# A change to a kernel

A Trainium2 kernel in Tile for eight cores. Each change is traced through the code before it is run; then its result is given, and at the end why.

## The inputs

From the reference program:

~~~python
D_MODEL = 2048
BATCH = 1
SEQ = 512
DEPTH = 1
RET_HEADS = 8
RET_QK_DIM = 128
RET_V_DIM = 128
RET_QK_WIDTH = RET_HEADS * RET_QK_DIM
RET_WIDTH = RET_HEADS * RET_V_DIM
CONV_WIDTH = D_MODEL // 2
CONV_GROUPS = 8
CONV_K = 3
CHUNK = 128
N_BRANCH = 2
ROPE_BASE = 10000.0
EPS = 1e-6
COL_SIZES = (RET_QK_WIDTH, RET_QK_WIDTH, RET_WIDTH, RET_WIDTH,
             CONV_WIDTH, CONV_WIDTH, CONV_WIDTH, CONV_WIDTH,
             N_BRANCH * D_MODEL)
COL_SPLITS = tuple(int(c) for c in np.cumsum(COL_SIZES)[:-1])
IN_COLS = int(sum(COL_SIZES))
BRANCH_WIDTH = RET_WIDTH
kernel_name = "hybrid_retention_shortconv_gated_block"
_drawn_inputs = setup_float32
def setup_float32(seed: int = 0) -> dict:
    key = jax.random.key(0)
    ks = jax.random.split(key, 12)
    f32 = jnp.float32
    x = jax.random.normal(ks[0], (BATCH, SEQ, D_MODEL), f32)
    norm_gain = 1.0 + 0.02 * jax.random.normal(ks[1], (DEPTH, D_MODEL), f32)
    w_in = jax.random.normal(ks[2], (DEPTH, D_MODEL, IN_COLS), f32) * D_MODEL ** -0.5
    base_logit = jnp.log(2.0 ** (5.0 + jnp.arange(RET_HEADS, dtype=f32)) - 1.0)
    decay_logit_fwd = base_logit[None] + 0.1 * jax.random.normal(ks[3], (DEPTH, RET_HEADS), f32)
    decay_logit_bwd = base_logit[None] + 0.1 * jax.random.normal(ks[4], (DEPTH, RET_HEADS), f32)
    ret_gn_gain = 1.0 + 0.02 * jax.random.normal(ks[5], (DEPTH, RET_WIDTH), f32)
    conv_w = jax.random.normal(ks[6], (DEPTH, CONV_K, CONV_WIDTH), f32) * CONV_K ** -0.5
    w_branch = jax.random.normal(ks[7], (DEPTH, N_BRANCH, BRANCH_WIDTH, D_MODEL), f32) * BRANCH_WIDTH ** -0.5
    w_out = jax.random.normal(ks[8], (DEPTH, D_MODEL, D_MODEL), f32) * D_MODEL ** -0.5
    final_gain = 1.0 + 0.02 * jax.random.normal(ks[9], (D_MODEL,), f32)
    return {"x": x, "norm_gain": norm_gain, "w_in": w_in,
            "decay_logit_fwd": decay_logit_fwd, "decay_logit_bwd": decay_logit_bwd,
            "ret_gn_gain": ret_gn_gain, "conv_w": conv_w, "w_branch": w_branch,
            "w_out": w_out, "final_gain": final_gain}
def setup_float32(seed=0):
    import zlib
    import numpy as np
    out = dict(_drawn_inputs(seed))
    spreads = {}
    factors = {'norm_gain': 3.16, 'ret_gn_gain': 8.0, 'final_gain': 2.784}
    for name, (base, spread) in spreads.items():
        noise = np.random.default_rng([zlib.crc32(name.encode()), seed]).standard_normal(out[name].shape)
        drawn = base * np.exp(spread * noise) if base else spread * noise
        out[name] = __import__('jax').numpy.asarray(drawn.astype(out[name].dtype))
    for name, factor in factors.items():
        out[name] = (out[name] * factor).astype(out[name].dtype)
    return out
def setup_inputs():
    return {k: jnp.asarray(v).astype(jnp.bfloat16) for k, v in setup_float32(0).items()}
~~~

## The kernel

This version passes the check below.

~~~python
import numpy as np
from concourse import bass, mybir
from concourse.masks import make_identity
F32 = mybir.dt.float32
BF16 = mybir.dt.bfloat16
ACT = mybir.ActivationFunctionType
OP = mybir.AluOpType
AX = mybir.AxisListType
ENG = mybir.EngineType
S = 512
D = 2048
NK = 16
EPS = 1e-6
SET_LN_EXP = "natural_log_exp_and_others"
SET_TANH = "exp_and_others"
LOCAL = [0, 1, 8, 9, 2, 10]
SHARED = [3, 4, 5, 6, 7, 11, 12, 13, 14, 15]
KORDER = LOCAL + SHARED
TA = 384
TB = S - TA
def input_shard_spec():
    return {}
def _rope_tables():
    pos = np.arange(S, dtype=np.float32)
    inv = (np.float32(10000.0) ** (-np.arange(0, 128, 2, dtype=np.float32) / 128)).astype(np.float32)
    ang = inv[:, None] * pos[None, :]
    cos, sin = np.cos(ang), np.sin(ang)
    return (
        np.concatenate([cos, cos], 0).astype(np.float32),
        np.concatenate([-sin, sin], 0).astype(np.float32),
    )
def kernel(tc, ins, outs):
    nc = tc.nc
    out = outs[0]
    pid = nc.partition_id()
    groups = [list(range(8))]
    x, w_in = ins["x"], ins["w_in"]
    cos_np, sin_np = _rope_tables()
    cos_d = nc.inline_tensor(cos_np, name="rope_cos")
    sin_d = nc.inline_tensor(sin_np, name="rope_sin")
    mm = nc.tensor.matmul
    act = nc.scalar.activation
    tt = nc.vector.tensor_tensor
    ts = nc.vector.tensor_scalar
    stt = nc.vector.scalar_tensor_tensor
    with (
        tc.sbuf_pool(name="big", bufs=1) as big,
        tc.sbuf_pool(name="wk", bufs=1) as wk,
        tc.psum_pool(name="ps", bufs=1) as ps,
    ):
        xs = [big.tile([128, 4, 256], BF16, name=f"xs{i}") for i in range(3)]
        rows = big.tile([128, 1024], BF16, name="rows")
        hL = {k: big.tile([128, S], BF16, name=f"hL{k}") for k in LOCAL}
        hs_own = big.tile([128, 10, 64], BF16, name="hs_own")
        hs_all = big.tile([128, 8, 10, 64], BF16, name="hs_all")
        rb_own = big.tile([128, 64], F32, name="rb_own")
        rb_all = big.tile([128, 8, 64], F32, name="rb_all")
        wA = [big.tile([128, 6, 128], BF16, name=f"wA{k}") for k in range(NK)]
        wB = [big.tile([128, 4, 2, 128], BF16, name=f"wB{k}") for k in range(4)]
        wm = [big.tile([128, 4, 2, 256], BF16, name=f"wm{k}", tag=f"wm{k}") for k in range(4)]
        wbr = [big.tile([128, 8, 256], BF16, name=f"wbr{i}") for i in range(2)]
        wo = big.tile([128, NK, 256], BF16, name="wo")
        br_all = [big.tile([128, 8, S], BF16, name=f"br_all{i}") for i in range(2)]
        mg_all = [big.tile([128, 8, 2, n], BF16, name=f"mg_all{i}") for i, n in enumerate((TA, TB))]
        fin_all = [big.tile([128, 8, 136], F32, name=f"fin_all{i}") for i in range(4)]
        xc = big.tile([128, 4, 256], BF16, name="xc")
        rb = rb_all[:].rearrange("p r t -> p (r t)")
        def b16(nm, n=S, tag=None):
            return wk.tile([128, n], BF16, name=nm, tag=tag or nm)
        def f32(nm, n=S, tag=None):
            return wk.tile([128, n], F32, name=nm, tag=tag or nm)
        bank_n = [0]
        def bank(i, dt=F32, n=S):
            bank_n[0] += 1
            return ps.tile([128, n], dt, name=f"b{i}_{bank_n[0]}", tag=f"b{i}")
        shared = [rb_all, hs_all, *br_all, *mg_all, *fin_all]
        with (
            tc.collective(replica_groups=groups, shared_outs=[t[:] for t in shared], sems=10) as cc,
            tc.manual_schedule(engines={ENG.PE, ENG.Activation, ENG.DVE, ENG.Pool, ENG.SP}),
        ):
            def bcast(i, dst, src, pattern):
                inc = cc.remote_dma_broadcast_einops(dst[:], src[:], remote_sem=cc.sems[i], repeat=pattern)
                cc.wait_inc(cc.sems[i], inc, acquire=[dst[:]])
            gsm = wk.tile([16, 128], BF16, name="gsm")
            csm = wk.tile([4, 128], BF16, name="csm")
            def load_strip(i, c0, eng):
                eng.dma_start(out=xs[i][:], in_=x[0, :, c0 : c0 + 256].rearrange("(b p) d -> p b d", p=128))
            def load_wA(k, eng):
                r = w_in[0, k * 128 : (k + 1) * 128, 0:8192].rearrange("p (j c) -> p j c", j=8)
                eng.dma_start(out=wA[k][:], in_=r[:, 0:6, bass.ds(pid * 128, 128)])
            def load_wB(q, eng):
                r = w_in[0, q * 512 : (q + 1) * 512, 0:8192].rearrange("(k p) (j c) -> p k j c", p=128, j=8)
                for g in range(2):
                    eng.dma_start(out=wB[q][:, :, g, :], in_=r[:, :, 6 + g, bass.ds(pid * 128, 128)])
            load_strip(0, 0, nc.sync)
            nc.scalar.dma_start(out=gsm[:], in_=ins["norm_gain"][0, :].rearrange("(k p) -> k p", p=128))
            load_strip(1, 1024, nc.sync)
            load_wA(0, nc.scalar)
            for h in range(2):
                nc.scalar.dma_start(
                    out=rows[h * 64 : (h + 1) * 64, :], in_=x[0, bass.ds(pid * 64, 64), h * 1024 : (h + 1) * 1024]
                )
            load_wA(1, nc.sync)
            load_wA(8, nc.sync)
            for h in range(2):
                nc.sync.dma_start(
                    out=xs[2][:, :, h * 128 : (h + 1) * 128],
                    in_=x[0, :, h * 1024 + 256 : h * 1024 + 384].rearrange("(b p) d -> p b d", p=128),
                )
            for k in (9, 2, 10):
                load_wA(k, nc.sync)
            ident = b16("ident", 128)
            make_identity(nc, ident[:])
            lgt = wk.tile([128, 2], BF16, name="lgt")
            for i, nm in enumerate(("decay_logit_fwd", "decay_logit_bwd")):
                nc.gpsimd.dma_start(out=lgt[:, i : i + 1], in_=ins[nm][0:1, bass.ds(pid, 1)].broadcast_to([128, 1]))
            nc.gpsimd.dma_start(out=csm[0:3, :], in_=ins["conv_w"][0, :, bass.ds(pid * 128, 128)])
            nc.gpsimd.dma_start(out=csm[3:4, :], in_=ins["ret_gn_gain"][:, bass.ds(pid * 128, 128)])
            onesf = f32("onesf", 128)
            nc.gpsimd.memset(onesf[:], 1.0)
            ones = b16("ones", 128)
            nc.gpsimd.memset(ones[:], 1.0)
            eps = f32("eps", 1)
            nc.gpsimd.memset(eps[:], EPS)
            ub = b16("ub", S + 2)
            nc.gpsimd.memset(ub[:, 0:1], 0.0)
            nc.gpsimd.memset(ub[:, S + 1 : S + 2], 0.0)
            diff = f32("diff", 896)
            nc.gpsimd.iota(diff[:], [[1, 896]], base=-384, channel_multiplier=-1, allow_small_or_imprecise_dtypes=True)
            nc.scalar.preload_act_table_set(SET_LN_EXP)
            i2 = f32("i2", 64)
            tt(i2[:], ident[:, 0:64], ident[:, 64:128], OP.add)
            perm = b16("perm", 128)
            nc.vector.tensor_copy(perm[:, 0:64], ident[:, 64:128])
            nc.vector.tensor_copy(perm[:, 64:128], ident[:, 0:64])
            accA = [bank(2 + i) for i in range(6)]
            gT = f32("gT", 16)
            cT = f32("cT", 4)
            def rhs_of(k, r0=0, r1=8):
                if k in hL:
                    return hL[k][:, r0 * 64 : r1 * 64]
                return hs_all[:, r0:r1, SHARED.index(k), :]
            def as_out(ap, k):
                return ap if k in hL else ap.rearrange("p (r t) -> p r t", t=64)
            def step_a(k):
                for i in range(6):
                    mm(
                        as_out(accA[i][:], k),
                        wA[k][:, i, :],
                        rhs_of(k),
                        start=k == KORDER[0],
                        stop=k == KORDER[-1],
                    )
            tpn = [0]
            def transp(k):
                si, off = {0: (0, 0), 1: (0, 128), 8: (1, 0), 9: (1, 128), 2: (2, 0), 10: (2, 128)}[k]
                tp = bank(tpn[0] % 2, BF16)
                tpn[0] += 1
                for b in range(4):
                    nc.tensor.transpose(tp[:, b * 128 : (b + 1) * 128], xs[si][:, b, off : off + 128], ident[:])
                ts(hL[k][:], tp[:], gT[:, k : k + 1], None, OP.mult)
            pt = bank(0, BF16, 16)
            nc.tensor.transpose(pt[:], gsm[:], ident[0:16, 0:16])
            tpn[0] += 1
            nc.vector.tensor_copy(gT[:], pt[:])
            transp(0)
            transp(1)
            step_a(0)
            sp = bank(tpn[0] % 2, BF16, 640)
            tpn[0] += 1
            for i in range(5):
                nc.tensor.transpose(sp[:, i * 128 : (i + 1) * 128], rows[:, (3 + i) * 128 : (4 + i) * 128], ident[:])
            spv = sp[:].rearrange("p (i h t) -> p i h t", i=5, h=2)
            for h in range(2):
                tt(
                    hs_own[:, h * 5 : (h + 1) * 5, :],
                    spv[:, :, h, :],
                    gT[:, h * 8 + 3 : h * 8 + 8].unsqueeze(2).broadcast_to([128, 5, 64]),
                    OP.mult,
                )
            bcast(0, hs_all, hs_own, "R p k t -> S p R k t")
            nc.gpsimd.memset(wA[3][0:1, 0, 0:2], 0.0)
            sqj = b16("sqj", 1024)
            ssq = f32("ssq", 1)
            act(sqj[:], rows[:], ACT.Square, accum_out=ssq[:])
            ssd = f32("ssd", 64)
            ts(ssd[:], i2[:], ssq[:], None, OP.mult)
            step_a(1)
            sb = bank(tpn[0] % 2, F32, 64)
            tpn[0] += 1
            mm(sb[:], onesf[:], ssd[:], start=True, stop=True)
            rbl = f32("rbl", 64)
            act(rbl[:], sb[:], ACT.Ln, scale=1.0 / D, bias=eps[:])
            act(rb_own[:], rbl[:], ACT.Exp, scale=-0.5)
            bcast(1, rb_all, rb_own, "R p t -> S p R t")
            transp(8)
            transp(9)
            step_a(8)
            transp(2)
            step_a(9)
            transp(10)
            step_a(2)
            step_a(10)
            pt2 = bank(tpn[0] % 2, BF16, 4)
            nc.tensor.transpose(pt2[:], csm[:], ident[0:4, 0:4])
            ts(cT[:], pt2[:], 0.5, None, OP.mult)
            cos, sin = f32("cos"), f32("sin")
            fgain = b16("fgain", 256)
            for k in SHARED[:6]:
                load_wA(k, nc.sync)
            nc.sync.dma_start(out=cos[:], in_=cos_d[:, :])
            nc.sync.dma_start(out=sin[:], in_=sin_d[:, :])
            for k in SHARED[6:]:
                load_wA(k, nc.sync)
            for q in range(4):
                load_wB(q, nc.sync)
            for q in range(4):
                r = w_in[0, q * 512 : (q + 1) * 512, 8192:12288].rearrange("(k p) (b d) -> p k b d", p=128, b=2)
                for b in range(2):
                    nc.sync.dma_start(out=wm[q][:, :, b, :], in_=r[:, :, b, bass.ds(pid * 256, 256)])
            for b in (1, 0):
                nc.sync.dma_start(
                    out=wbr[b][:],
                    in_=ins["w_branch"][0, b].rearrange("(k p) d -> p k d", p=128)[:, :, bass.ds(pid * 256, 256)],
                )
            nc.sync.dma_start(
                out=wo[:], in_=ins["w_out"][0].rearrange("(k p) d -> p k d", p=128)[:, :, bass.ds(pid * 256, 256)]
            )
            nc.sync.dma_start(
                out=xc[:], in_=x[0].rearrange("(b p) d -> p b d", p=128)[:, :, bass.ds(pid * 256, 256)]
            )
            nc.sync.dma_start(
                out=fgain[:], in_=ins["final_gain"][bass.ds(pid * 256, 256)].unsqueeze(0).broadcast_to([128, 256])
            )
            lgf = f32("lgf", 2)
            t_a = f32("t_a", 2)
            act(t_a[:], lgt[:], ACT.Abs)
            act(t_a[:], t_a[:], ACT.Exp, scale=-1.0)
            act(t_a[:], t_a[:], ACT.Ln, bias=1.0)
            ts(lgf[:], lgt[:], 0.0, None, OP.min)
            tt(lgf[:], lgf[:], t_a[:], OP.subtract)
            nlgb = f32("nlgb", 1)
            ts(nlgb[:], lgf[:, 1:2], -1.0, None, OP.mult)
            dec = f32("dec", 896)
            ts(dec[:], diff[:], 0.0, lgf[:, 0:1], OP.max, OP.mult)
            ts(diff[:], diff[:], 0.0, nlgb[:], OP.min, OP.mult)
            tt(dec[:], dec[:], diff[:], OP.add)
            act(dec[:], dec[:], ACT.Exp)
            ts(dec[:], dec[:], 128.0 ** -0.5, None, OP.mult)
            nc.scalar.preload_act_table_set(SET_TANH)
            rb2 = f32("rb2")
            tt(rb2[:], rb, rb, OP.mult)
            tt(cos[:], cos[:], rb, OP.mult)
            tt(sin[:], sin[:], rb, OP.mult)
            for k in SHARED:
                step_a(k)
            aq, ak, av, agr, acb, acc_c = accA
            qa, ka, tq, tk, vT = b16("qa"), b16("ka"), b16("tq"), b16("tk"), b16("vT")
            ccn, cbn, gcn, grn = b16("ccn"), b16("cbn"), b16("gcn"), b16("grn")
            act(ka[:], ak[:], ACT.Copy)
            tt(tk[:], ak[:], cos[:], OP.mult)
            act(qa[:], aq[:], ACT.Copy)
            tt(tq[:], aq[:], cos[:], OP.mult)
            tt(vT[:], av[:], rb, OP.mult)
            tt(grn[:], agr[:], rb, OP.mult)
            tgr = f32("tgr", tag="diff")
            act(tgr[:], grn[:], ACT.Tanh, scale=0.5)
            def step_b(acc, g, k0, k1):
                for n in range(k0, k1):
                    k = KORDER[n]
                    mm(as_out(acc[:], k), wB[k // 4][:, k % 4, g, :], rhs_of(k), start=n == 0, stop=n == NK - 1)
            acx = bank(0)
            step_b(acx, 0, 0, 9)
            rk = bank(1)
            mm(rk[:], perm[:], ka[:], start=True, stop=True)
            rq = bank(3)
            mm(rq[:], perm[:], qa[:], start=True, stop=True)
            kr, qr = b16("kr"), b16("qr")
            tt(kr[:], rk[:], sin[:], OP.mult)
            tt(kr[:], kr[:], tk[:], OP.add)
            tt(qr[:], rq[:], sin[:], OP.mult)
            tt(qr[:], qr[:], tq[:], OP.add)
            tt(ccn[:], acc_c[:], rb2[:], OP.mult)
            step_b(acx, 0, 9, NK)
            vp = bank(2, BF16)
            for b in range(4):
                nc.tensor.transpose(vp[:, b * 128 : (b + 1) * 128], vT[:, b * 128 : (b + 1) * 128], ident[:])
            vt = b16("vt")
            act(vt[:], vp[:], ACT.Copy)
            ats = []
            for jb in range(4):
                sc = bank([4, 1, 3, 2][jb])
                mm(sc[:], kr[:, jb * 128 : (jb + 1) * 128], qr[:], start=True, stop=True)
                at = b16(f"at{jb}", tag=["qa", "ka", "tq", "tk"][jb])
                tt(at[:], sc[:], dec[:, 384 - 128 * jb : 896 - 128 * jb], OP.mult)
                ats.append(at)
            gconv = bank(5)
            step_b(gconv, 1, 0, 9)
            ob = bank(4)
            for jb in range(4):
                mm(ob[:], vt[:, jb * 128 : (jb + 1) * 128], ats[jb][:], start=jb == 0, stop=jb == 3)
            step_b(gconv, 1, 9, NK)
            ms = bank(0)
            tt(ub[:, 1 : S + 1], acx[:], ccn[:], OP.mult)
            cv = f32("cv")
            act(cv[:], ub[:, 0:S], ACT.Copy, scale=cT[:, 0:1])
            stt(grn[:], tgr[:], 1.0, grn[:], OP.add, OP.mult)
            ts(grn[:], grn[:], cT[:, 3:4], None, OP.mult)
            osq = b16("osq")
            act(osq[:], ob[:], ACT.Square)
            og, bret = b16("og"), b16("bret")
            tt(og[:], ob[:], grn[:], OP.mult)
            stt(cv[:], ub[:, 1 : S + 1], cT[:, 1:2], cv[:], OP.mult, OP.add)
            stt(cv[:], ub[:, 2 : S + 2], cT[:, 2:3], cv[:], OP.mult, OP.add)
            tt(cbn[:], acb[:], rb, OP.mult)
            tt(cbn[:], cbn[:], cv[:], OP.mult)
            tgc = f32("tgc", tag="cv")
            tt(gcn[:], gconv[:], rb, OP.mult)
            act(tgc[:], gcn[:], ACT.Tanh, scale=0.5)
            nc.scalar.preload_act_table_set(SET_LN_EXP)
            mm(ms[:], ones[:], osq[:], start=True, stop=True)
            orr = f32("orr", tag="diff")
            act(orr[:], ms[:], ACT.Ln, scale=1.0 / 128, bias=eps[:])
            act(orr[:], orr[:], ACT.Exp, scale=-0.5)
            nc.scalar.preload_act_table_set(SET_TANH)
            stt(gcn[:], tgc[:], 1.0, gcn[:], OP.add, OP.mult)
            bconv = b16("bconv")
            tt(bconv[:], cbn[:], gcn[:], OP.mult)
            bcast(2, br_all[1], bconv, "R p f -> S p R f")
            tt(bret[:], og[:], orr[:], OP.mult)
            bcast(3, br_all[0], bret, "R p f -> S p R f")
            RNG = [(0, 6), (6, 8)]
            gates = {}
            def gate(h, dt, br, bk):
                r0, r1 = RNG[h]
                n = (r1 - r0) * 64
                acc = bank(bk, F32, n)
                for i, k in enumerate(KORDER):
                    mm(
                        as_out(acc[:], k),
                        wm[k // 4][:, k % 4, br, dt * 128 : (dt + 1) * 128],
                        rhs_of(k, r0, r1),
                        start=i == 0,
                        stop=i == NK - 1,
                    )
                gn = wk.tile([128, n], BF16, name=f"gn{h}{dt}{br}", tag=f"gn{h}")
                tt(gn[:], acc[:], rb[:, r0 * 64 : r1 * 64], OP.mult)
                gs = wk.tile([128, n], F32, name=f"gs{h}{dt}{br}")
                act(gs[:], gn[:], ACT.Tanh, scale=0.5)
                gates[h, dt, br] = gs
            def up(h, bks):
                r0, r1 = RNG[h]
                n = (r1 - r0) * 64
                mg = wk.tile([128, 2, n], BF16, name=f"mg{h}")
                us = {}
                for i, (br, dt) in enumerate([(1, 0), (1, 1), (0, 0), (0, 1)]):
                    acc = bank(bks[i], F32, n)
                    for k in range(8):
                        mm(
                            acc[:],
                            wbr[br][:, k, dt * 128 : (dt + 1) * 128],
                            br_all[br][:, k, r0 * 64 : r1 * 64],
                            start=k == 0,
                            stop=k == 7,
                        )
                    u = wk.tile([128, n], BF16, name=f"u{h}{br}{dt}")
                    stt(u[:], gates[h, dt, br][:], 1.0, acc[:], OP.add, OP.mult)
                    us[br, dt] = u
                    if br == 0:
                        tt(mg[:, dt, :], us[0, dt][:], us[1, dt][:], OP.add)
                bcast(4 + h, mg_all[h], mg, "R p t f -> S p R t f")
            def fin(t, bk):
                h, tl = (0, t) if t < 3 else (1, 0)
                acc = bank(bk, F32, 256)
                for k in range(NK):
                    mm(
                        acc[:],
                        mg_all[h][:, k // 2, k % 2, tl * 128 : (tl + 1) * 128],
                        wo[:, k, :],
                        start=k == 0,
                        stop=k == NK - 1,
                    )
                y = f32(f"y{t}", 256, tag=f"y{t % 2}")
                stt(y[:], acc[:], 0.5, xc[:, t, :], OP.mult, OP.add)
                pay = f32(f"pay{t}", 136)
                nc.gpsimd.memset(pay[:, 128:136], 0.0)
                sqy = b16(f"sqy{t}", 256)
                act(sqy[:], y[:], ACT.Square, accum_out=pay[:, 128:129])
                tt(pay[:, 0:128].bitcast(BF16), y[:], fgain[:], OP.mult)
                bcast(6 + t, fin_all[t], pay, "R p f -> S p R f")
            def store(t):
                ot = big.tile([128, 8, 256], BF16, name=f"ot{t}", tag=f"wm{t}")
                st = f32(f"st{t}", 1)
                nc.vector.tensor_reduce(
                    st[:], fin_all[t][:, :, 128:129].rearrange("p r o -> p (r o)"), axis=AX.X, op=OP.add
                )
                act(st[:], st[:], ACT.Ln, scale=1.0 / D, bias=eps[:])
                act(st[:], st[:], ACT.Exp, scale=-0.5)
                ts(ot[:], fin_all[t][:].bitcast(BF16)[:, :, 0:256], st[:], None, OP.mult)
                nc.sync.dma_start(
                    out=out[0, t * 128 : (t + 1) * 128, :].rearrange("p (r f) -> p r f", r=8), in_=ot[:]
                )
            gate(0, 0, 1, 1)
            gate(0, 1, 1, 2)
            gate(0, 0, 0, 3)
            gate(0, 1, 0, 5)
            up(0, [6, 7, 4, 0])
            gate(1, 0, 1, 0)
            gate(1, 1, 1, 1)
            gate(1, 0, 0, 2)
            gate(1, 1, 0, 3)
            nc.scalar.preload_act_table_set(SET_LN_EXP)
            up(1, [4, 5, 6, 7])
            fin(0, 0)
            fin(1, 1)
            fin(2, 2)
            store(0)
            fin(3, 3)
            store(1)
            store(2)
            store(3)
~~~

## The check

Each version is built for the chip and then run in the instruction-level simulator with its race detector on. The run must end, and the outputs must be finite and agree with the reference within bounds. A version can fail by a data race, a semaphore race, a deadlock, NaN or inf, wrong values, a read of memory that it has not written, or a refusal by the build. The simulator fills memory that was never written with NaN and refuses most reads of bytes that still belong to an earlier tile. Tile gives a tile its slot at its first write; tiles of one tag take their slots in the order in which the code first writes them, while other ready work may be reordered; a deadlock over slots is found when the kernel is built. The race detector takes semaphore waits and drains, with what follows from them, as order. Queue order serves between TensorE's matmuls and transposes, except in the row-tile case below; on another engine it does not order a compute instruction's write after an earlier compute instruction's read, whatever the distance. It also counts as data races, when nothing orders them, two engines on one PSUM bank and 32-partition quadrant, reads included; two matmuls from different row tiles of one tiling mode into one bank and quadrant; and two Pool instructions in which different Q7 cores both read or both write the same 16 partitions, the cores being counted from each operand's start partition. A wait on an engine's compute instruction covers its earlier compute instructions. Most reads of SBUF or PSUM bytes last written under another tensor's name are refused, padding included.

## Change 1, to the kernel above

~~~diff
--- before.py
+++ after.py
@@ -1,6 +1,8 @@
 import numpy as np
 from concourse import bass, mybir
+from concourse.libnrt import PhysicalAddress
 from concourse.masks import make_identity
+from concourse.replica_groups import get_dma_mask_from_physical, logical_to_physical_core_id
 F32 = mybir.dt.float32
 BF16 = mybir.dt.bfloat16
 ACT = mybir.ActivationFunctionType
@@ -81,6 +83,23 @@
             def bcast(i, dst, src, pattern):
                 inc = cc.remote_dma_broadcast_einops(dst[:], src[:], remote_sem=cc.sems[i], repeat=pattern)
                 cc.wait_inc(cc.sems[i], inc, acquire=[dst[:]])
+            def send_to_rank0(i, dst, src):
+                for arm in tc.SwitchCoreId([ENG.Pool], n=128):
+                    rank = arm.logical % 8
+                    to = logical_to_physical_core_id(arm.logical - rank, arm.node_id_4)
+                    pa = PhysicalAddress.from_phys(to)
+                    mask = get_dma_mask_from_physical(arm.pa.phys, to)
+                    use = sum(1 << e for e in [e for e in range(16) if mask >> e & 1][:8])
+                    cc.remote_dma(
+                        dst[:, rank, :],
+                        src[:],
+                        remote_sem=cc.sems[i],
+                        pid=pa.pnc,
+                        routing_id=pa.rid,
+                        dma_engine_mask=use,
+                    )
+                    if rank == 0:
+                        cc.wait_inc(cc.sems[i], 64, acquire=[dst[:]])
             gsm = wk.tile([16, 128], BF16, name="gsm")
             csm = wk.tile([4, 128], BF16, name="csm")
             def load_strip(i, c0, eng):
@@ -387,7 +406,7 @@
                 sqy = b16(f"sqy{t}", 256)
                 act(sqy[:], y[:], ACT.Square, accum_out=pay[:, 128:129])
                 tt(pay[:, 0:128].bitcast(BF16), y[:], fgain[:], OP.mult)
-                bcast(6 + t, fin_all[t], pay, "R p f -> S p R f")
+                send_to_rank0(6 + t, fin_all[t], pay)
             def store(t):
                 ot = big.tile([128, 8, 256], BF16, name=f"ot{t}", tag=f"wm{t}")
                 st = f32(f"st{t}", 1)
~~~

### Trace

1. The diff by hunk.
   - Imports: `PhysicalAddress`, `get_dma_mask_from_physical` and `logical_to_physical_core_id` are added.
   - New helper `send_to_rank0(i, dst, src)`: a Pool switch over core ids with 128 arms. Each arm computes a target core, an engine mask and one `cc.remote_dma` into `dst[:, rank, :]` with `cc.sems[i]`. Under `if rank == 0` there is a `cc.wait_inc` of 64 with `acquire=[dst[:]]`.
   - In `fin`: `bcast(6 + t, fin_all[t], pay, ...)` becomes `send_to_rank0(6 + t, fin_all[t], pay)`. This touches semaphores 6 to 9, `fin_all[0..3]` and `pay0..pay3`. No PSUM bank or pool tag changes.

2. Names and target. `arm.logical` runs over 0 to 127 and `rank = arm.logical % 8`. For arm 0, rank is 0 and `to` is the physical id of logical 0. For arm 5, rank is 5 and the target logical id is 5 - 5 = 0. For arm 13, rank is 5 and the target is 8. For arm 127, rank is 7 and the target is 120. So every arm addresses the first core of its own group of eight, which matches `groups = [list(range(8))]` when the kernel runs on cores 0 to 7. No arm addresses another group.

3. Shapes. `fin_all[t]` is `[128, 8, 136]` F32, so `dst[:, rank, :]` is `[128, 136]` F32, 544 bytes per partition at byte offset 544 * rank. For rank 0 that is 0 to 543, for rank 4 it is 2176 to 2719, and for rank 7 it is 3808 to 4351, which ends exactly at 8 * 544 = 4352. `src[:]` is `pay{t}`, `[128, 136]` F32. The shapes match, no cast occurs, and both sides are SBUF. The eight slices are disjoint, so the eight senders do not overwrite each other.

4. Is all of `pay` written before it is sent? `nc.gpsimd.memset(pay[:, 128:136], 0.0)` covers columns 128 to 135, the `act` with `accum_out=pay[:, 128:129]` rewrites column 128, and `tt(pay[:, 0:128].bitcast(BF16), ...)` fills columns 0 to 127 with 256 bf16 values. All 136 columns are written under the name `pay{t}`. Each `pay{t}` has its own tag, since `f32` uses the name as the tag, so no later tile takes its slot while a send is in flight. This closes.

5. Does 64 fit the increments? The mask keeps the first 8 set bits, `[:8]`. If at least 8 bits are set, one send uses 8 engines, and eight senders with one increment per engine give 8 * 8 = 64. The Trainium skill says that each participating engine's last descriptor posts a strongly ordered +1, and that only the full count means all data landed. On that reading 64 is the full total and cannot be met by a subset. How many bits the physical mask holds and how the remote form counts are not printed. Each `cc.sems[6 + t]` serves one `t` only: 6, 7, 8 and 9 for t = 0 to 3, inside `sems=10`. No different increment can meet the wait.

6. Could rank 0 deadlock? On rank 0 its own send precedes the wait in the same arm. Other ranks send without waiting on rank 0's later steps: `fin(1)` on rank 5 needs `mg_all`, which every rank still receives through `bcast(4 + h, ...)`. Hence each of the eight sends is reached, and the wait for t = 0 does not hold up any peer. No cycle appears in the printed lines.

7. Rank 0's reads. `store(t)` reduces `fin_all[t][:, :, 128:129]` and scales `fin_all[t][:].bitcast(BF16)[:, :, 0:256]`. On rank 0 all eight slices have landed after the wait with `acquire=[dst[:]]`, and the read follows that acquire. The reduce covers 8 sums per partition and `ts` covers 8 * 256 columns. Rank 0's result has the same content as before.

8. Who writes `fin_all[t]` on the other ranks? Before the change, `bcast` used the pattern `"R p f -> S p R f"`, which delivered each rank's `pay` to every rank, and every rank waited. After it, the arm for rank 5 issues one `remote_dma` whose destination is on rank 0, and skips the wait because `rank == 0` is false. Nothing in the arm writes rank 5's own `fin_all[t]`. The other lines that name `fin_all` are its allocation, the `shared` list and the reads in `store`. No memset covers it. So on ranks 1 to 7 all 4352 bytes per partition of each `fin_all[t]` have no writer.

9. Do those ranks read it? `store(0)`, `store(1)`, `store(2)` and `store(3)` stand outside any switch and run on every core. On rank 5, `nc.vector.tensor_reduce` reads `fin_all[0][:, :, 128:129]`, which still holds the NaN fill, so `st` is NaN. Then `Ln` and `Exp` pass it on, and `ts(ot[:], ...)` multiplies NaN bytes by NaN. The `dma_start` into `out[0, 0:128, :]` stores that on rank 5.

10. Might this count as another tile's bytes? `fin_all{i}` comes from the pool `big` with `bufs=1` and its own names, and no printed tile shares those tags. The bytes were therefore never written, rather than left over from an earlier tile. The symptom is the NaN fill, in `st` first and then in `ot`.

11. Could only rank 0's output be compared? The name of the helper suggests a design in which rank 0 alone holds the result. The check's text asks that outputs be finite, and which cores' outputs are collected is not printed. Even then the unguarded `store` computes NaN on seven cores along the way.

12. Weighing. The address, shape, semaphore count and rank 0 ordering close on the printed lines, apart from the engine count of the physical mask. The missing delivery to ranks 1 to 7 is certain on every schedule, and is met at the first `tensor_reduce` of `store(0)`. The forecast is NaN from unwritten memory. A report as a read of unwritten memory is the near alternative, and a pass is possible only if the non-zero cores are disregarded.

Verdict before the run: it produces NaN or inf (chance of passing: 25 in 100).

### Result

The version read memory that it had not written, or went out of bounds.

~~~text
concourse.bass_interp.WorkerFailure: Worker process crashed during simulation: 5 (exit code 1), 6 (exit code 1), 7 (exit code 1), 8 (exit code 1)
Worker 5 raised RuntimeError: Attempt to read data for sbuf tensor fin_all0_155 (id: 51) accessed memory that's uninitialized
(The other workers' errors are in this exception's `raised`, and on stderr.)
~~~

## Trying a fix

Steps 8 and 9 found this fault. Worker 5's message names `fin_all0_155`, the tile `fin_all[0]`. Its first reader is `tensor_reduce` in the unguarded `store(0)`, and only `arm.logical - rank` receives the payloads. The repair confines all four stores to rank 0.

~~~diff
--- before.py
+++ after.py
@@ -434,7 +434,6 @@
             fin(1, 1)
             fin(2, 2)
-            store(0)
             fin(3, 3)
-            store(1)
-            store(2)
-            store(3)
+            with tc.If(pid < 1):
+                for t in range(4):
+                    store(t)
~~~

Cores other than rank 0 skip every read of `fin_all`; rank 0 reads each after the count of 64. All four sends precede the one conditional block, so no peer waits on a store. The risks are that outputs of ranks 1 to 7 are compared although no store writes them, that the conditional mishandles tile slots or the acquire, and that the engine mask does not give 64. A pass is slightly more likely than a failure. Chance of passing: 57 in 100.

The patched version passed the check.

The run confirms that guarding the four stores removes the refused read; that 64 suffices is shown in the simulator only, as the patched version was not run on a chip. The patch cures the fault and keeps the send to rank 0. It gives up the stores of `out` on ranks 1 to 7, and the early place of `store(0)`, which now follows `fin(3, 3)`. No run tested that move alone.

## Why change 1 failed

The check's text decides: memory that was never written may as a rule not be read. Before the change, `bcast` wrote `fin_all[t]` on every rank and so protected the stores. The wait announced for rank 0 orders later accesses and brings no data elsewhere.

On a chip (not run) those ranks would store values computed from stale SBUF bytes, while rank 0 receives all eight slices. So only the checker objects, if rank 0's output alone counts.

The trace in hindsight. The cause was right, the forecast symptom was not. Step 8 decided it: "Nothing in the arm writes rank 5's own `fin_all[t]`".

Step 9 is false from "so `st` is NaN" to its end: the read was refused and raised an error, so no NaN was passed on and nothing was stored. Step 10's "The symptom is the NaN fill, in `st` first and then in `ot`", step 11's "computes NaN on seven cores" and step 12's "The forecast is NaN from unwritten memory" fail with it; the alternative that step 12 named came about. Step 8's "skips the wait" holds only for the arm: readers after the join still wait for the padded count.

Step 5 rested on the unprinted engine mask. The patched version keeps 64, which supports the count in the simulator. Step 6 treated the announcement as a wait in sequence, though it executes nothing; no cycle still holds. Step 11's doubt is settled only as likely: the patched version stores `out` on rank 0 alone and passed, so the other ranks' outputs are likely not compared.

To carry over. When an all-to-all broadcast becomes a send to one rank, check every unguarded later reader of the destination on the ranks that no longer receive it, and find who writes those bytes there first.
